# A change to a kernel

A Trainium2 kernel in raw Bass. Each change is traced through the code before it is run; then its result is given, and at the end why.

## The inputs

From the reference program:

~~~python
D_MODEL = 2048
BATCH = 1
SEQ = 256
DEPTH = 1
HG_HEADS = 8
HG_KDIM = 128
HG_VDIM = 128
HG_QF = HG_HEADS * HG_KDIM
HG_WIDTH = HG_HEADS * HG_VDIM
HG_CHUNK = 64
AT_HEADS = 16
AT_KV_HEADS = 2
AT_HEAD_DIM = 64
AT_GROUP = AT_HEADS // AT_KV_HEADS
AT_WIDTH = AT_HEADS * AT_HEAD_DIM
AT_KV_WIDTH = AT_KV_HEADS * AT_HEAD_DIM
WINDOW = 128
BLOCK = 128
D_FF = 4 * D_MODEL
EPS = 1e-6
SPLIT_SIZES = (HG_QF, HG_QF, HG_WIDTH, HG_WIDTH, AT_WIDTH, AT_KV_WIDTH, AT_KV_WIDTH, D_MODEL, D_MODEL)
D_IN = sum(SPLIT_SIZES)
N_DIFF_HEADS = 8
DIFF_QK_DIM = 64
DIFF_V_DIM = 2 * DIFF_QK_DIM
N_DSA_HEADS = 8
DSA_HEAD_DIM = 128
N_IDX_HEADS = 16
IDX_DIM = 64
INDEX_TOPK = 256
D_FF_2 = ((8 * D_MODEL // 3 + 255) // 256) * 256
ROPE_THETA = 500000.0
ROPE_FRACTION = 4
Q_BLOCK = 128
ADA_CHUNKS = 6
RMS_EPS = 1e-6
DIFF_Q = N_DIFF_HEADS * 2 * DIFF_QK_DIM
DIFF_K = N_DIFF_HEADS * 2 * DIFF_QK_DIM
DIFF_V = N_DIFF_HEADS * DIFF_V_DIM
DSA_Q = N_DSA_HEADS * DSA_HEAD_DIM
IDX_K = IDX_DIM
def setup_inputs(seed=0):
    out = dict(first_inputs(seed))
    for name, value in second_inputs(seed + 1).items():
        if name != "x":
            out[name + "_2"] = value
    return out
def setup_inputs(seed=0):
    import zlib
    import numpy as np
    out = dict(_drawn_inputs(seed))
    spreads = {}
    factors = {'q_norm': 3.48,
     'k_norm': 3.366,
     'sinks': 6.792,
     'g_attn_pre_2': 3.259,
     'g_attn_post_2': 4.676,
     'g_ffn_pre_2': 3.479,
     'g_ffn_post_2': 4.841,
     'lambda_q1_2': 64.0,
     'lambda_k1_2': 200.0,
     'lambda_q2_2': 4.103,
     'g_diff_sub_2': 5.543}
    for name, (base, spread) in spreads.items():
        noise = np.random.default_rng([zlib.crc32(name.encode()), seed]).standard_normal(out[name].shape)
        drawn = base * np.exp(spread * noise) if base else spread * noise
        out[name] = __import__('jax').numpy.asarray(drawn.astype(out[name].dtype))
    for name, factor in factors.items():
        out[name] = (out[name] * factor).astype(out[name].dtype)
    return out
~~~

## The kernel

This version passes the check below. Parts that the changes do not touch are left out, as marked.

~~~python
from contextlib import ExitStack
import numpy as np
import concourse.bass as bass
from concourse import mybir
F32 = mybir.dt.float32
F32R = mybir.dt.float32r
I32 = mybir.dt.int32
ACT = mybir.ActivationFunctionType
ALU = mybir.AluOpType
AX = mybir.AxisListType
P = 128
T = 256
D = 2048
ND = D // P
# ... lines 15 to 21 left out
Z_HQ, Z_HF, Z_HI, Z_HG, Z_AQ, Z_AK, Z_AV, Z_AK_RAW, Z_MIX = 0, 8, 16, 24, 32, 40, 42, 43, 32
Z_DQ, Z_DK, Z_DV, Z_SQ, Z_SK, Z_SV, Z_IQ, Z_IKW, Z_IK, Z_FF2 = 0, 8, 16, 24, 32, 33, 34, 42, 43, 32
C_NMIX, C_NFFN, C_GAPRE, C_GAPOST, C_GFPRE, C_GFPOST, C_C, C_LB, C_HG, C_GD, C_QN, C_KN = (
    0, 16, 32, 48, 64, 80, 96, 112, 120, 121, 122, 123)
NCOL = 124
HALF = 1024
KT_PANEL = 4
class Layer:
    def __init__(self, before, steps, wide=None):
# ... lines 31 to 70 left out
RAW_SLOTS = 4
PANEL_INC = 64
N_VECTORS = 14
N_SMALL = 10
def build(nc, x, norm_mix, w_in, lb_logits, hg_norm, q_norm, k_norm, sinks, w_hg_out, w_at_out,
# ... lines 76 to 84 left out
    with ctx:
# ... lines 86 to 92 left out
        turned_r = at("turned_r", [P, 2, P], F32, 96)
# ... lines 94 to 97 left out
        xin = at("xin", [P, 2, D], F32, 124)
        xn = at("xn", [P, 2, D], F32, 140)
# ... lines 100 to 102 left out
        te = at("te", [P, 4, T], F32, 172)
# ... lines 104 to 118 left out
        ident = at("ident", [P, P], F32, 199)
# ... lines 120 to 125 left out
        ones = at("ones", [P, P], F32, 200)
        rstd = at("rstd", [P, 2, T], F32, 200.5)
# ... lines 128 to 130 left out
        cols = at("cols", [P, NCOL + 96], F32, 203.5)
# ... lines 132 to 142 left out
        eps = sm_cols[:, 32:33]
# ... lines 144 to 151 left out
        x_sum, x_root = sm_cols[:, 60:62], sm_cols[:, 62:64]
# ... lines 153 to 180 left out
        gs = at("gs", [P, 2, 512], F32, 168)
# ... lines 182 to 196 left out
        ps = ctx.enter_context(nc.psum_tensor("ps", [P, 8, 512], F32))
        sems = {}
        def sem(name):
            if name not in sems:
                sems[name] = ctx.enter_context(nc.semaphore(name))
            return sems[name]
        raw_loaded = [sem(f"raw_loaded{i}") for i in range(RAW_SLOTS)]
        wh_ready, wl_ready, half_used = sem("wh_ready"), sem("wl_ready"), sem("half_used")
        tile_done, half_copied, tile_summed = sem("tile_done"), sem("half_copied"), sem("tile_summed")
        ada_loaded = [sem(f"ada_loaded{i}") for i in range(4)]
# ... lines 207 to 213 stand in the diff
            return v[:, k0:k0 + (kt or v.shape[1]), :]
        win, win2 = kview(w_in), kview(w_in_2)
        G_HG, G_AT = 5376, 5376 + D
        @block.sync
        def _(sp):
            slots = raw[:].rearrange("p s (k n) -> p s k n", k=KT_PANEL)
            def load(p, slot, parts):
                sp.wait_ge(wl_ready, 2 * p + 2)
                for n, (c0, width, src) in enumerate(parts):
                    inc = 16 if n < len(parts) - 1 else PANEL_INC - 16 * n
# ... lines 224 to 231 stand in the diff
                sp.dma_start(dst, src).then_inc(signal, 16)
            def small_arrays():
                small(rows1[:], b_ada_2[0].rearrange("(r p) -> r p", p=P), vectors_loaded)
                for c, v in ((C_NFFN, norm_ffn), (C_GAPRE, g_attn_pre_2),
# ... lines 236 to 238 left out
                    small(rows2[c:c + r.shape[0], :], r, vectors_loaded)
                for h in range(2):
                    small(rows2[C_QN:C_QN + 1, 64 * h:64 * h + 64], q_norm, vectors_loaded)
# ... lines 242 to 250 left out
                sp.dma_start(hmask[:], k_hmask).then_inc(sem("masks_loaded"), 16)
                sp.dma_start(scan1[:], k_scan).then_inc(sem("masks_loaded"), 16)
                assert list(loads.values()) == [N_VECTORS, N_SMALL], loads
            for i in range(0, 5):
                for s in range(2):
# ... lines 256 to 261 stand in the diff
            whg, wat = kview(w_hg_out), kview(w_at_out)
            for s in range(8):
                c0 = (G_HG, G_AT)[s % 2] + 512 * (s // 2)
                for k in range(4):
                    load(LG.panel + 4 * s + k, k, [(0, 512, ks(win, k)[:, :, c0:c0 + 512])])
            for q in range(4):
                for i, w in enumerate((whg, wat)):
# ... lines 269 to 321 left out
            for q in range(4):
                sp.wait_ge(sem("row_updated"), 8 + q + 1)
                sp.dma_start(out[0, 0:P, 512 * q:512 * q + 512], x_back[:, 0, 512 * q:512 * q + 512]
                             ).then_inc(sem("out_stored"), 16)
            sp.wait_ge(sem("out_stored"), 128)
# ... lines 327 to 358 left out
        def bank(t, n):
            return 4 * (t % 2) + n
        @block.tensor
        def _(pe):
            def step(p, dp, t, dt, tiles, rhs, panels=4, split=None, after={}):
                pe.wait_ge(tile_summed, 4 * (t + dt) + 4)
# ... lines 365 to 386 left out
            def across(a, p, panels, b, lhs, split=None, after={}, apart=0):
# ... lines 388 to 406 left out
                for h in range(last + 1 - apart):
# ... lines 408 to 410 left out
                    if h in after:
                        after[h]()
# ... lines 413 to 418 left out
            def from_hs(n, k):
                return hs[:, k, :]
# ... lines 421 to 427 stand in the diff
                                          start=True, stop=True)
                mm.then_inc(sem("norm_summed"), 1)
            def out_turn(q):
                pe.wait_ge(across_summed, 2 * q + 2)
                for i in range(2):
                    for a in range(2):
                        k = 4 * q + 2 * i + a
                        for t in range(2):
                            mm = nc.tensor.transpose(ps[:, (4, 6, 0, 2)[q] + i, a * T + t * P:a * T + (t + 1) * P],
                                                     x_rows[:, t, k * P:(k + 1) * P], ident[:])
                    mm.then_inc(sem("rows_turned"), 1)
            def rows_turn(f, j, tokens=(0, 1)):
                src, b = (a_rows, f_rows)[f], 4 * f + j % 4
                if j >= 4:
                    pe.wait_ge(sem("hs_value"), ND * f + 2 * (j - 4) + 2)
# ... lines 443 to 466 left out
            def pair_spreads(ns, banks, part=None):
                pe.wait_ge(sem("set_inverted"), PN_SETS.index(ns) + 1)
                for i, n in enumerate(ns):
                    if part is not None and n not in part:
                        continue
                    if i >= len(banks):
                        pe.wait_ge(sem("pair_normed"), n - len(banks) + 1)
                    for a in range(2):
                        c = P * (pair_norms[n][2] + a)
                        mm = nc.tensor.matmul(ps[:, banks[i % len(banks)], a * T:(a + 1) * T],
# ... lines 477 to 493 stand in the diff
                nc.tensor.transpose(ps[:, 4, P:P + NCOL], rows2[:], ident[0:NCOL, 0:NCOL]
# ... lines 495 to 506 stand in the diff
            for s in range(2, 4):
                step(4 * s, 0, s, 0, FULL, from_hs)
            for d in range(2):
                pe.wait_ge(tile_summed, 20 + 4 * d)
                across(d, 16 + 4 * d, 4, 4 * d, normed_part)
            for s in range(6, 10):
                if s < 8:
                    pe.wait_ge(sem("v_ready"), 2 * s - 10)
                step(4 * s, 0, s - 2, 0, FULL, from_hs)
            def query_sums():
                pe.wait_ge(tile_summed, 4 * 9 + 4)
# ... lines 518 to 534 left out
            def hg_states(h):
# ... lines 536 to 538 left out
                else:
                    pe.wait_ge(sem("v_ready"), 4)
# ... lines 541 to 593 left out
            def swa_mix(u):
                g, heads = unit_heads(u)
                pe.wait_ge(sem("v_ready"), 5)
                pe.wait_ge(SWA["pt_ready"], 2 * (u + 1))
                for j, m in enumerate(heads):
                    dst = ps[half(m), 6, 0:T]
# ... lines 600 to 605 left out
            def heads_of_first(n):
# ... lines 607 to 623 left out
                if n == 25:
                    pe.wait_ge(sem("v_ready"), 5)
# ... lines 626 to 636 left out
            for s in range(8):
                if s < 2:
                    pe.wait_ge(tile_summed, 4 * LY.step + 4 + 4 * s)
                else:
                    pe.wait_ge(sem("gate_copied"), 2 * s - 2)
                across(2 + s, LG.panel + 4 * s, 4, (2, 0)[s % 2], normed_part,
                       after={h: heads_of_first_after(8 * s + h) for h in range(8)})
# ... lines 644 to 659 left out
            for q in range(4):
                if q == 1:
                    pe.wait_ge(sem("gate_copied"), 16)
                if q >= 2:
                    pe.wait_ge(sem("hs_lo"), ND * FILL_MIXED + 4 * q - 4)
# ... lines 665 to 671 left out
            for d in range(4):
                if d in (0, 2):
                    pe.wait_ge(sem("hs_lo"), ND * FILL_MIXED + (12, 16)[d // 2])
                across(18 + d, L4.panel + 4 * d, 4, (4, 6, 0, 2)[d], mixed_part,
                       split=(sem("hs_lo"), ND * FILL_MIXED) if d == 0 else None,
                       after={2: out_turn_after(d - 1) if d else mixed_turn_after(3)})
            def ffn_chunk(c):
                t = LF1.step + 4 * c
                for s in range(4):
                    if s < 2:
                        pe.wait_ge(across_summed, 8 * c + 4 + 4 * s)
# ... lines 683 to 689 stand in the diff
                pe.wait_ge(tile_summed, 4 * (t + 4) + 4)
                for d in range(4):
                    if d == 2:
                        pe.wait_ge(tile_summed, 4 * (t + 4) + 8)
# ... lines 694 to 698 left out
            def index_prepare():
                pe.wait_ge(tile_summed, 4 * L8B.step + 8)
# ... lines 701 to 707 left out
            def index_scores(i):
                if i == 0:
                    pe.wait_ge(sem("rope_done"), 6)
                    pe.wait_ge(sem("v_ready"), 7)
# ... lines 712 to 766 left out
            def diff_mix(u):
                pe.wait_ge(DIFF["pt_ready"], u + 1)
                pe.wait_ge(sem("v_ready"), 9 if u < 4 else 11)
# ... lines 770 to 800 left out
            step(L7.panel, 0, L7.step, 0, FULL, from_hs, split=(sem("hs_lo"), ND * FILL_A),
                 after={h: turn_after(0, 3 + h) for h in range(5)})
            step(L7.panel + 4, 0, L7.step + 1, 0, FULL, from_hs)
            step(L7.panel + 8, 0, L7.step + 2, 0, FULL[:2] + [(2 * P, 80)], from_hs)
            def narrow_step(i):
                p = L7N.panel + 4 * i
                if i == 0:
                    pe.wait_ge(tile_summed, 4 * L8B.step + 4)
# ... lines 809 to 836 left out
            for d in range(2):
                pe.wait_ge(sem("proj_copied"), 22 + 2 * d)
                across(38 + d, L7V.panel + 4 * d, 4, 2 * d, values_part,
                       after={h: heads_after(72 + 8 * d + h) for h in range(8)})
            pe.wait_ge(sem("hs_lo"), ND * FILL_ATT + 8)
            for s in range(4):
                if s < 2:
                    pe.wait_ge(sem("v_ready"), 9 + 2 * s)
                else:
                    pe.wait_ge(across_copied, 2 * s - 2)
                across(40 + s, L8A.panel + 2 * s, 2, 2 * (s % 2), dsa_part,
                       after={h: heads_after(88 + 4 * s + h) for h in range(4)})
            for s in range(4):
# ... lines 850 to 853 left out
                across(44 + s, L8B.panel + 2 * s, 2, 2 * s, diff_part,
                       split=(sem("hs_lo"), ND * FILL_ATT + 8) if s == 0 else None, apart=4 if s == 3 else 0)
            rows_turns(1)
            ff2_lo = sem("ff2_lo")
            for c in range(3):
# ... lines 859 to 861 left out
                for s in range(steps):
# ... lines 863 to 870 left out
                    step(up + 4 * s, 0, t + s, 0, FULL, from_hs, split=(sem("hs_lo"), ND * FILL_F) if first else None,
                         after={h: turn_after(1, 3 + h) for h in range(5)} if first else {})
                pe.wait_ge(tile_summed, 4 * (t + steps) + 4)
                for d in range(4):
                    if d == 2:
                        pe.wait_ge(tile_summed, 4 * (t + steps) + 8)
# ... lines 877 to 879 left out
        def _(act):
            def feed(h, dp):
# ... lines 882 to 888 stand in the diff
                                     ).then_inc(wh_ready, 1)
                at_half = h + 2 * dp - 4
# ... lines 891 to 912 left out
            def copy_halves(t, dt, p_end, dp, widths=(P, P, P, P)):
                last = len(widths) - 1
                for n, m in enumerate(widths):
# ... lines 916 to 919 left out
                    act.wait_ge(tile_summed, 4 * (t + dt) + n + 5)
                    nc.scalar.activation(te[0:m, n, :], ps[0:m, bank(t, n), T:2 * T], ACT.Copy
                                         ).then_inc(half_copied, 1 if n < 3 and n < last else 4 - n)
# ... lines 923 to 953 left out
            def hs_high(f, j):
                for k in (2 * j, 2 * j + 1):
                    act.wait_ge(sem("hs_value"), ND * f + k + 1)
                    nc.scalar.activation(hs[:, k, 0:T], ts[:, k % 4, :], ACT.Copy).then_inc(sem("hs_hi"), 1)
# ... lines 958 to 972 left out
            def pair_roots(ns, b):
# ... lines 974 to 976 left out
                nc.scalar.activation(rstd[0:20, 1, :], ps[0:20, b, 0:T], ACT.Sqrt, bias=eps[0:20, :],
                                     scale=1.0 / 64).then_inc(sem("set_rooted"), 1)
# ... lines 979 to 995 stand in the diff
                    k = 2 * j + a
                    nc.scalar.activation(hs[:, k, 0:T], ps[:, 4 + j % 4, a * T:(a + 1) * T], ACT.Copy,
                                         scale=cols[:, C_NMIX + k:C_NMIX + k + 1]).then_inc(sem("hs_hi"), 1)
            act.wait_ge(sem("cols_ready"), 1)
# ... lines 1000 to 1002 left out
            def setup_funcs():
                act.wait_ge(sem("setup_values"), 1)
                nc.scalar.activation(csil, cols[:, C_C:C_C + ND], ACT.Silu).then_inc(sem("setup_funcs"), 1)
                nc.scalar.activation(lbc, lbc, ACT.Exp).then_inc(sem("setup_funcs"), 1)
                nc.scalar.activation(lame, lamd, ACT.Exp).then_inc(sem("setup_funcs"), 1)
            def trig_table(w):
# ... lines 1009 to 1012 left out
                nc.scalar.activation(trig[:, w, 0, :], trig[:, w, 0, :], ACT.Sin, bias=half_pi, scale=-1.0
                                     ).then_inc(sem("trig_made"), 1)
            for s in range(2):
                for h in range(8):
# ... lines 1017 to 1023 stand in the diff
                        nc.scalar.activation(bada, ps[:, 4, 0:96], ACT.Copy).then_inc(sem("cols_ready"), 1)
                        act.dma_start(dup[:], k_dup).then_inc(sem("masks_loaded"), 16)
# ... lines 1026 to 1037 left out
            def hg_values(d):
                for i in range(2):
                    if i == 0:
                        act.wait_ge(across_done, d + 1)
# ... lines 1042 to 1049 stand in the diff
                hg_values(d)
            def hg_exps(lo, n, shifted):
                b = slice(lo % 4, lo % 4 + n)
                act.wait_ge(sem("hg_shifted"), shifted)
                nc.scalar.activation(eb[:, b, :], ea[:, b, :], ACT.Exp, scale=-1.0).then_inc(sem("hg_exp"), 1)
                nc.scalar.activation(ec[:, b, :], cum[:, lo:lo + n, :], ACT.Exp).then_inc(sem("hg_exp"), 1)
                nc.scalar.activation(ea[:, b, :], ea[:, b, :], ACT.Exp).then_inc(sem("hg_exp"), 1)
                nc.scalar.activation(ed[:, b, :], ed[:, b, :], ACT.Exp, scale=-1.0).then_inc(sem("hg_exp"), 1)
            def func(t0, fn, steps):
                act.wait_ge(tile_summed, 4 * steps + 8)
                nc.scalar.activation(z[:, t0:t0 + 8, :], z[:, t0:t0 + 8, :], fn).then_inc(sem("hg_func"), 1)
            for s in range(6, 11):
                for h in range(8):
# ... lines 1063 to 1080 left out
                    if (s, h) == (10, 1):
                        act.wait_ge(tile_summed, 4 * 7 + 12)
# ... lines 1083 to 1093 left out
            def keys_out(t0, n, count, b):
                act.wait_ge(sem("keys_doubled"), count)
                nc.scalar.activation(z[:, t0:t0 + n, :], ps[:, b, 0:n * T].rearrange("p (a t) -> p a t", a=n),
                                     ACT.Copy).then_inc(sem("keys_ready"), 1)
            def hg_token(h):
# ... lines 1099 to 1101 left out
                nc.scalar.activation(tok[:, h % 2, :, :], ps[:, 4, 0:T].rearrange("p (a c) -> p a c", a=2),
                                     ACT.Copy).then_inc(sem("hg_tok"), 1)
# ... lines 1104 to 1121 left out
            def swa_high(u):
                act.wait_ge(sem("ohg_lo"), 8)
                act.wait_ge(SWA["mixed"], 2 * (u + 1))
                nc.scalar.activation(oat[:, u, 0:T], ps[:, 6, 0:T], ACT.Copy).then_inc(SWA["out_hi"], 1)
            def heads_of_first(n):
# ... lines 1127 to 1139 left out
                if n == 24:
                    act.wait_ge(sem("v_turned"), 1)
                    nc.scalar.activation(vt1[:], ps[:, 7, 0:2 * P].rearrange("p (a c) -> p a c", a=2), ACT.Copy
                                         ).then_inc(sem("v_ready"), 1)
                if n == 28:
                    for h in range(8):
                        act.wait_ge(sem("hg_gated"), h // 2 + 1)
                        nc.scalar.activation(ohg[:, h, 0:T], z[:, Z_HI + h, :], ACT.Copy).then_inc(sem("ohg_hi"), 1)
# ... lines 1148 to 1153 left out
            def gates_out(s):
                if s:
                    act.wait_ge(sem("gate_stored"), 16 * s)
                for i in range(2):
                    if i == 0:
# ... lines 1159 to 1165 stand in the diff
            def gates_back(q):
                act.wait_ge(sem("gate_stored"), 128 if q else 32)
                if q:
# ... lines 1169 to 1202 left out
            def hidden(c):
                for s in range(4):
                    p, t = LF1.panel + 4 * s, LF1.step + 4 * c + s
                    for h in range(8):
                        feed(2 * p + h + 4, 32 * c)
                        if (c, s) == (0, 0):
                            if h == 1:
                                row_squares(R_OUT, x_rows, 3, across_summed, 6, junk=unused_out)
                            if h == 2:
# ... lines 1212 to 1218 stand in the diff
                    for n in range(4):
                        act.wait_ge(sem("ff_value"), 16 * c + 4 * s + n + 1)
                        nc.scalar.activation(ff[:, 4 * s + n, 0:T], ts[:, n, :], ACT.Copy
# ... lines 1222 to 1249 left out
            def rope_roll(r):
                t0, n, w = ropes[r]
                act.wait_ge(sem("rolled_clear"), 1)
                if r < 4:
                    act.wait_ge(tile_summed, 4 * (L7.step + r // 2) + 12)
                elif r == 4:
                    act.wait_ge(tile_summed, 4 * L8B.step + 8)
# ... lines 1257 to 1291 left out
            def diff_pt(u):
# ... lines 1293 to 1296 left out
                nc.scalar.activation(pt1[:, u % 2, :], ps[:, 6, 0:3 * P], ACT.Copy).then_inc(DIFF["pt_ready"], 1)
# ... lines 1298 to 1304 left out
            def heads_of_second(n):
                if n == 25:
# ... lines 1307 to 1309 left out
                                         ).then_inc(sem("v_ready"), 1)
                    nc.scalar.activation(iw, ps[:, 6, 2 * P:2 * P + 32].rearrange("p (a c) -> p a c", a=2), ACT.Copy,
                                         scale=1.0 / 32).then_inc(sem("v_ready"), 1)
# ... lines 1313 to 1324 left out
                    act.wait_ge(sem("hs_lo"), ND * FILL_ATT + 8)
# ... lines 1326 to 1390 left out
                                         ).then_inc(sem("v_ready"), 1)
# ... lines 1392 to 1431 left out
            def gated(p, t, u):
# ... lines 1433 to 1440 left out
                for n in range(2):
                    act.wait_ge(sem("ff2_value"), u[0] + u[1] + n + 1)
                    nc.scalar.activation(ff[:, u[1] + n, 0:T], ts[:, 2 + n, :], ACT.Copy).then_inc(sem("ff2_hi"), 1)
# ... lines 1444 to 1478 left out
        def _(dve):
            chain = [0]
            def link(ins):
                chain[0] += 1
                ins.then_inc(sem("dve_chain"), 1)
                dve.wait_ge(sem("dve_chain"), chain[0])
                return ins
# ... lines 1486 to 1499 left out
            def ada_add(chunk, k):
# ... lines 1501 to 1504 left out
                else:
                    dve.wait_ge(ada_used, 16 * chunk + k + 4)
                    ins = nc.vector.scalar_tensor_tensor(out=ada_acc[:], in0=ada_ring[k % 4], scalar=csil[:, k:k + 1],
                                                         in1=ada_acc[:], op0=ALU.mult, op1=ALU.add)
                ins.then_inc(ada_used, 1)
            def ada_fold(chunk):
# ... lines 1511 to 1514 left out
                nc.vector.tensor_reduce(ada_part[:].rearrange("p i j -> p j i"),
                                        ada_turned[:].rearrange("p (j i c) -> p j i c", i=4, c=32), AX.X, ALU.add
                                        ).then_inc(ada_folded, 1)
            def ada_close(chunk):
                dve.wait_ge(ada_back, 64 * (chunk + 1))
                sums = mod[:, 8 * chunk:8 * chunk + 8]
                link(nc.vector.tensor_reduce(sums, ada_quarters[:].rearrange("p r j -> p j r"), AX.X, ALU.add))
                nc.vector.tensor_tensor(sums, sums, bada[:, 8 * chunk:8 * chunk + 8], ALU.add).then_inc(ada_read, 1)
            def total(t, dt, n, dst, m=P, inc=1):
# ... lines 1524 to 1529 stand in the diff
                for k in range(4 * q, 4 * q + 4):
                    dve.wait_ge(sem("hs_hi"), ND * FILL_FFN + k + 1)
                    nc.vector.scalar_tensor_tensor(
                        out=hs[:, k, T:2 * T], in0=ps[:, (4, 5, 6, 7, 0, 1, 2, 3)[k // 2], k % 2 * T:k % 2 * T + T],
                        scalar=cols[:, C_NFFN + k:C_NFFN + k + 1], in1=hs[:, k, 0:T],
                        op0=ALU.mult, op1=ALU.subtract).then_inc(sem("hs_lo"), 1)
# ... lines 1536 to 1546 left out
            def hs_low(fill, j):
                for k in (2 * j, 2 * j + 1):
                    dve.wait_ge(sem("hs_hi"), ND * fill + k + 1)
                    nc.vector.tensor_tensor(hs[:, k, T:2 * T], ts[:, k % 4, :], hs[:, k, 0:T], ALU.subtract
                                            ).then_inc(sem("hs_lo"), 1)
            def row_add(a, p_end, b, dst, src, d, r):
# ... lines 1553 to 1557 left out
                nc.vector.tensor_tensor(dst[:, r, c], src[:, r, c], ps[:, b + r, :], ALU.add).then_inc(across_summed, 1)
# ... lines 1559 to 1565 left out
            def rows_reduce(i, squares, tokens=slice(0, 2)):
                dve.wait_ge(sem("row_squared"), squares)
                nc.vector.tensor_reduce(row_sum[i][:, tokens], row_sq[i].rearrange("p (r d) -> p r d", r=2)[:, tokens, :],
                                        AX.X, ALU.add).then_inc(sem("row_reduced"), 1)
# ... lines 1570 to 1573 left out
            FILLS = [(R_A, x_rows, a_rows, a1, mod[:, 0:ND], FILL_A), (R_F, x_back, f_rows, a2, mod[:, 48:48 + ND], FILL_F)]
            def rows_normed(f, q, r):
                i, src, dst, _, _, _ = FILLS[f]
# ... lines 1577 to 1579 left out
            def rows_value(f, j):
                _, _, _, gain, shift, fill = FILLS[f]
                dve.wait_ge(sem("rows_turned"), 8 * f + j + 9)
                for k in (2 * j, 2 * j + 1):
                    if k >= 4:
                        dve.wait_ge(sem("hs_lo"), ND * fill + k - 3)
# ... lines 1586 to 1624 left out
            nc.vector.memset(ones[:], 1.0).then_inc(sem("consts_set"), 1)
            nc.vector.memset(eps, EPS).then_inc(sem("consts_set"), 1)
            nc.vector.memset(half_pi, float(np.pi / 2)).then_inc(sem("consts_set"), 1)
            nc.vector.memset(m8[:, 0, 0:2], 0.0).then_inc(wl_ready, 2 * RAW_SLOTS)
            nc.vector.memset(m8[:, 0, 2:4], 0.0).then_inc(half_used, WH_SLOTS)
# ... lines 1630 to 1642 stand in the diff
                    k = 2 * j + a
# ... lines 1644 to 1657 stand in the diff
                dve.wait_ge(small_loaded, 16 * N_SMALL)
                dve.wait_ge(sem("cols_ready"), 3)
                link(nc.vector.tensor_tensor(lbc, cols[:, C_LB:C_LB + 8], cols[:, C_LB:C_LB + 8], ALU.subtract))
                link(nc.vector.tensor_tensor(lam_in[:, 0, :], lam_in[:, 0, :], lam_in[:, 1, :], ALU.mult))
                link(nc.vector.tensor_tensor(lam_in[:, 1, :], lam_in[:, 2, :], lam_in[:, 3, :], ALU.mult))
                link(nc.vector.tensor_reduce(lamd, lam_in[:, 0:2, :], AX.X, ALU.add))
                link(nc.vector.tensor_scalar(gdiff, feat(C_GD), 1.0 - lam_init, None, ALU.mult))
# ... lines 1665 to 1681 left out
            def angles(w):
                if w:
                    dve.wait_ge(sem("angle_ready"), 1)
                link(nc.vector.tensor_copy(ang[:], posi[:]))
                link(nc.vector.tensor_scalar(ang[:], ang[:], invf[:, w:w + 1], None, ALU.mult))
                link(nc.vector.tensor_scalar(rnd[:], ang[:], float(1 / two_pi), magic, ALU.mult, ALU.add))
                link(nc.vector.tensor_scalar(rnd[:], rnd[:], -magic, None, ALU.add))
                for c in parts:
                    link(nc.vector.scalar_tensor_tensor(out=ang[:], in0=rnd[:], scalar=-c, in1=ang[:],
                                                        op0=ALU.mult, op1=ALU.add))
                if w:
                    dve.wait_ge(sem("trig_made"), 3)
# ... lines 1694 to 1706 stand in the diff
                        setup_second()
                    if s == 1 and h in (1, 5):
                        angles(h // 4)
# ... lines 1710 to 1733 left out
            def hg_products(h):
                for dst, src in ((ed, Z_HF), (eb, Z_HF), (ea, Z_HQ), (ec, Z_HQ)):
                    if dst is ec:
                        dve.wait_ge(sem("hg_decay"), max(1, h - 2))
                    nc.vector.tensor_tensor(dst[:, h % 4, :], dst[:, h % 4, :], z[:, src + h, :], ALU.mult
                                            ).then_inc(sem("hg_prepared"), 1)
# ... lines 1740 to 1747 stand in the diff
                        for j in range(8):
                            f = z[:, Z_HF + j, :]
                            nc.vector.tensor_scalar(f, f, omlb[:, j:j + 1], lbc[:, j:j + 1], ALU.mult, ALU.add
                                                    ).then_inc(sem("hg_forget"), 1)
                    if (s, h) == (7, 2):
                        dve.wait_ge(sem("hg_func"), 3)
                        k8 = z[:, Z_HF:Z_HF + 8, :]
                        nc.vector.tensor_scalar(k8, k8, -1.0, 1.0, ALU.mult, ALU.add).then_inc(sem("hg_key"), 1)
# ... lines 1756 to 1769 left out
                    if (s, h) == (9, 0):
                        link(nc.vector.memset(factors[:].bitcast(F32), 0.0))
# ... lines 1772 to 1779 stand in the diff
                    dve.wait_ge(sem("hg_mixed"), h - 1)
                nc.vector.copy_predicated(att[:, h % 2, :], hmask[:], ps[:, 5, 0:T]).then_inc(sem("hg_att"), 1)
            def hg_advance(h):
                dve.wait_ge(sem("hg_kv"), 2 * h + 2)
                for c in range(3):
# ... lines 1785 to 1787 left out
                    else:
                        dve.wait_ge(sem("hg_state"), 3 * h + c)
                        ins = nc.vector.scalar_tensor_tensor(
# ... lines 1791 to 1889 left out
            def mixed_low(q):
                for k in range(4 * q, 4 * q + 4):
                    dve.wait_ge(sem("hs_hi"), ND * FILL_MIXED + k // 2 * 2 + 2)
                    nc.vector.tensor_tensor(hs[:, k, T:2 * T],
                                            ps[:, (4, 0)[q % 2] + k % 4 // 2, k % 2 * T:k % 2 * T + T], hs[:, k, 0:T],
                                            ALU.subtract).then_inc(sem("hs_lo"), 1)
# ... lines 1896 to 1916 left out
            def ffn_up(c):
                for s in range(4):
                    p, t = LF1.panel + 4 * s, LF1.step + 4 * c + s
                    u = 4 * s
                    for h in range(8):
# ... lines 1922 to 1924 left out
                        if (c, s, h) == (0, 0, 2):
                            rows_reduce(R_OUT, 8 * R_OUT + 8)
                            rows_invert(R_OUT, 1)
                            for i in range(2):
                                nc.vector.tensor_scalar(turned_r[:, i, :], ident[:], row_root[R_OUT][:, i:i + 1], None,
                                                        ALU.mult).then_inc(sem("row_diagonal"), 1)
# ... lines 1931 to 1945 stand in the diff
                    for n in range(4):
                        dve.wait_ge(sem("ff_hi"), 16 * c + u + n + 1)
# ... lines 1948 to 1988 left out
            def rope_add(r):
                t0, n, _ = ropes[r]
                dve.wait_ge(sem("rope_cos"), r + 1)
                nc.vector.tensor_tensor(z[:, t0:t0 + n, :], z[:, t0:t0 + n, :], ts[:, 2 * (r % 2):2 * (r % 2) + n, :],
                                        ALU.add).then_inc(sem("rope_done"), 1)
            def index_add(i):
                dve.wait_ge(sem("idx_relu"), i + 1)
                for qt in range(2):
                    if i:
                        dve.wait_ge(sem("idx_added"), 2 * i + qt - 1)
                    nc.vector.scalar_tensor_tensor(out=sc[:, QT[qt]], in0=rl[:, i % 4, QT[qt]],
                                                   scalar=iw[:, qt, i:i + 1], in1=sc[:, QT[qt]],
                                                   op0=ALU.mult, op1=ALU.add).then_inc(sem("idx_added"), 1)
# ... lines 2002 to 2068 left out
                                            ).then_inc(sem("hs_lo"), 1)
# ... lines 2070 to 2084 left out
                    dve.wait_ge(sem("v_ready"), 7)
# ... lines 2086 to 2276 left out
~~~

## The check

Each version is built for the chip and then run in the instruction-level simulator with its race detector on. The run must end, and the outputs must be finite and agree with the reference within bounds. A version can fail by a data race, a semaphore race, a deadlock, NaN or inf, wrong values, a read of memory that it has not written, or a refusal by the build. The simulator fills memory that was never written with NaN and refuses most reads of bytes that still belong to an earlier tile.

## Change 1, to the kernel above

~~~diff
--- before.py
+++ after.py
@@ -207,7 +207,7 @@
         across_done, across_copied, across_summed = sem("across_done"), sem("across_copied"), sem("across_summed")
         ada_used, ada_folded, ada_read = sem("ada_used"), sem("ada_folded"), sem("ada_read")
         ada_spilled, ada_back = sem("ada_spilled"), sem("ada_back")
-        vectors_loaded, small_loaded, x_loaded = sem("vectors_loaded"), sem("small_loaded"), [sem("x_loaded0"), sem("x_loaded1")]
+        vectors_loaded, small_loaded, x_loaded = sem("vectors_loaded"), sem("small_loaded"), [sem(f"x_loaded{q}") for q in range(4)]
         block = ctx.enter_context(nc.Block())
         def kview(w, k0=0, kt=None):
             v = w[0].rearrange("(k p) n -> p k n", p=P)
@@ -224,8 +224,6 @@
                     sp.dma_start(slots[:, slot, :, c0:c0 + width], src).then_inc(raw_loaded[slot], inc)
             def ks(v, k):
                 return v[:, KT_PANEL * k:KT_PANEL * (k + 1)]
-            for t in range(2):
-                sp.dma_start(xin[:, t, :], x[0, t * P:(t + 1) * P, :]).then_inc(x_loaded[t], 16)
             loads = {vectors_loaded: 0, small_loaded: 0}
             def small(dst, src, signal=small_loaded):
                 loads[signal] += 1
@@ -256,6 +254,10 @@
                     if (i, s) == (0, 1):
                         small_arrays()
                     for k in range(4):
+                        if (i, s, k) == (0, 0, 0):
+                            sp.dma_start(slots[:, 0, 0:2, :], win[:, 0:2, 0:512]).then_inc(sem("first_loaded"), 16)
+                            sp.dma_start(slots[:, 0, 2:4, :], win[:, 2:4, 0:512]).then_inc(raw_loaded[0], PANEL_INC)
+                            continue
                         load(8 * i + 4 * s + k, k, [(0, 512, win[:, 4 * k:4 * k + 4, bass.ds(1024 * i + 512 * s, 512)])])
             for k in range(4):
                 load(40 + k, k, [(0, 256, ks(win, k)[:, :, 5120:5376])])
@@ -421,7 +423,7 @@
             def ff_part(k, c0):
                 return ff[:, k, c0:c0 + P]
             def factors_across():
-                pe.wait_ge(sem("row_diagonal"), 2)
+                pe.wait_ge(sem("row_diagonal"), 4)
                 pe.wait_ge(sem("hs_lo"), ND * FILL_FFN + 12)
                 for i in range(2):
                     mm = nc.tensor.matmul(ps[:, bank(LF1.step + 1, 0), i * P:(i + 1) * P], ones[:], turned_r[:, i, :],
@@ -477,17 +479,24 @@
                                               spread[:, c:c + P], factors[:], start=True, stop=True)
                     mm.then_inc(sem("pair_spread"), 1)
             def first_turn(j):
-                pe.wait_ge(sem("x_normed"), 2 * (j // 2) + 2)
+                pe.wait_ge(x_loaded[j // 2], 16)
                 if j >= 4:
                     pe.wait_ge(sem("hs_lo"), 2 * (j - 4) + 2)
                 for a in range(2):
                     for t in range(2):
                         mm = nc.tensor.transpose(ps[:, 4 + j % 4, a * T + t * P:a * T + (t + 1) * P],
-                                                 xn[:, t, (2 * j + a) * P:(2 * j + a + 1) * P], ident[:])
+                                                 xin[:, t, (2 * j + a) * P:(2 * j + a + 1) * P], ident[:])
                 mm.then_inc(sem("xn_turned"), 1)
             def first_turn_after(j):
                 return lambda: first_turn(j)
+            def factors_of_x():
+                pe.wait_ge(sem("row_diagonal"), 2)
+                pe.wait_ge(sem("hs_lo"), 12)
+                for i in range(2):
+                    mm = nc.tensor.matmul(ps[:, 5, i * P:(i + 1) * P], ones[:], turned_r[:, i, :], start=True, stop=True)
+                mm.then_inc(sem("norm_summed"), 1)
             def vectors_turn():
+                factors_of_x()
                 pe.wait_ge(vectors_loaded, 16 * N_VECTORS)
                 pe.wait_ge(sem("hs_lo"), 10)
                 nc.tensor.transpose(ps[:, 4, 0:96], rows1[:], ident[0:96, 0:96])
@@ -495,12 +504,13 @@
                                     ).then_inc(sem("vectors_turned"), 1)
             pe.wait_ge(sem("ident_loaded"), 32)
             nc.tensor.transpose(ps[:, 3, 0:ND], rows2[0:ND, :], ident[0:ND, 0:ND]).then_inc(sem("vectors_turned"), 1)
-            for j in range(4):
-                first_turn(j)
+            first_turn(0)
+            first_turn(1)
             step(0, 0, 0, 0, FULL, from_hs, split=(sem("hs_lo"), 0),
-                 after=dict([(h, first_turn_after(4 + h)) for h in range(4)] + [(5, vectors_turn)]))
+                 after=dict([(h, first_turn_after(2 + h)) for h in range(6)] + [(6, vectors_turn)]))
             pe.wait_ge(sem("hs_lo"), ND)
             pe.wait_ge(sem("cols_ready"), 3)
+            pe.wait_ge(sem("rooted"), 1)
             step(4, 0, 1, 0, FULL, from_hs)
             def normed_part(k, c0):
                 return hs[:, k, c0:c0 + P]
@@ -683,7 +693,7 @@
                     if (c, s) == (0, 0):
                         pe.wait_ge(sem("hs_lo"), ND * FILL_FFN + 8)
                     if (c, s) == (0, 1):
-                        pe.wait_ge(sem("rooted"), 1)
+                        pe.wait_ge(sem("rooted"), 2)
                     step(LF1.panel + 4 * s, 32 * c, t + s, 0, FULL, from_hs,
                          split=(sem("hs_lo"), ND * FILL_FFN) if (c, s) == (0, 0) else None,
                          after={1: out_turn_after(3), 4: factors_across} if (c, s) == (0, 0) else {})
@@ -882,7 +892,9 @@
                 if h >= N_HALVES:
                     return
                 slot, q = (h // 2) % RAW_SLOTS, h % 2
-                if q == 0:
+                if h == 0:
+                    act.wait_ge(sem("first_loaded"), 16)
+                elif q == 0 or h == 1:
                     act.wait_ge(raw_loaded[slot], PANEL_INC * (h // 8 + 1) + PANEL_INC // 4 * dp)
                 act.wait_ge(half_used, h + 2 * dp + 1)
                 nc.scalar.activation(wh[:, h % WH_SLOTS, :], raw[:, slot, HALF * q:HALF * (q + 1)], ACT.Copy
@@ -979,17 +991,22 @@
             act.dma_start(ident[:], k_ident).then_inc(sem("ident_loaded"), 16)
             act.dma_start(rows2[C_NMIX:C_NMIX + ND, :], norm_mix.rearrange("a (r p) -> (a r) p", p=P)
                           ).then_inc(sem("ident_loaded"), 16)
+            x_tokens = x[0].rearrange("(t p) d -> p t d", t=2)
+            for q in range(4):
+                act.dma_start(xin[:, :, 512 * q:512 * q + 512], x_tokens[:, :, 512 * q:512 * q + 512]
+                              ).then_inc(x_loaded[q], 16)
             act.wait_ge(sem("consts_set"), 3)
             nc.scalar.activation(m8[:, 1, 4:5], eps, ACT.Sqrt)
-            for t in range(2):
-                act.wait_ge(x_loaded[t], 16)
+            act.wait_ge(sem("vectors_turned"), 1)
+            nc.scalar.activation(cols[:, 0:ND], ps[:, 3, 0:ND], ACT.Copy).then_inc(sem("cols_ready"), 1)
+            def x_square(t):
+                for q in range(4):
+                    act.wait_ge(x_loaded[q], 16)
                 nc.scalar.activation(xn[:, t, :], xin[:, t, :], ACT.Square, accum_out=x_sum[:, t:t + 1]
                                      ).then_inc(sem("x_squared"), 1)
-                if t == 0:
-                    act.wait_ge(sem("vectors_turned"), 1)
-                    nc.scalar.activation(cols[:, 0:ND], ps[:, 3, 0:ND], ACT.Copy).then_inc(sem("cols_ready"), 1)
-            act.wait_ge(sem("x_squared"), 2)
-            nc.scalar.activation(x_root, x_sum, ACT.Sqrt, bias=eps, scale=1.0 / D).then_inc(sem("x_rooted"), 1)
+                if t:
+                    act.wait_ge(sem("x_squared"), 2)
+                    nc.scalar.activation(x_root, x_sum, ACT.Sqrt, bias=eps, scale=1.0 / D).then_inc(sem("x_rooted"), 1)
             def first_high(j):
                 act.wait_ge(sem("xn_turned"), j + 1)
                 for a in range(2):
@@ -1017,7 +1034,11 @@
                     feed(8 * s + h + 4, 0)
                     if s == 0 and h < 4:
                         first_high(4 + h)
+                    if s == 0 and h in (4, 5):
+                        x_square(h - 4)
                     if (s, h) == (0, 6):
+                        act.wait_ge(sem("norm_summed"), 1)
+                        nc.scalar.activation(rstd[:, 0, :], ps[:, 5, 0:T], ACT.Copy).then_inc(sem("rooted"), 1)
                         act.wait_ge(sem("vectors_turned"), 2)
                         nc.scalar.activation(cols[:, ND:NCOL], ps[:, 4, P + ND:P + NCOL], ACT.Copy
                                              ).then_inc(sem("cols_ready"), 1)
@@ -1042,8 +1063,9 @@
                     else:
                         act.wait_ge(half_used, 8 * (5 + d) + 4)
                     nc.scalar.activation(z[:, Z_HI + 4 * d:Z_HI + 4 * d + 4, i * P:(i + 1) * P],
-                                         ps[:, 4 * d + i, :].rearrange("p (h c) -> p h c", h=4), ACT.Copy
-                                         ).then_inc(sem("v_ready"), 1)
+                                         ps[:, 4 * d + i, :].rearrange("p (h c) -> p h c", h=4), ACT.Copy,
+                                         scale=x_root[:, i:i + 1]).then_inc(sem("v_ready"), 1)
+            act.wait_ge(sem("x_rooted"), 2)
             for d in range(2):
                 for h in range(8):
                     feed(32 + 8 * d + h + 4, 0)
@@ -1159,7 +1181,7 @@
                         act.wait_ge(across_done, s + 3)
                     else:
                         act.wait_ge(half_used, 2 * (LG.panel + 4 * s) + 12)
-                    nc.scalar.activation(gs[:, i, :], ps[:, (2, 0)[s % 2] + i, :], ACT.Copy
+                    nc.scalar.activation(gs[:, i, :], ps[:, (2, 0)[s % 2] + i, :], ACT.Copy, scale=x_root[:, i:i + 1]
                                          ).then_inc(sem("gate_copied"), 1)
                 act.wait_ge(sem("gate_copied"), 2 * s + 2)
                 act.dma_start(gate_spill[s], gs[:].rearrange("p i c -> p (i c)")).then_inc(sem("gate_stored"), 16)
@@ -1212,7 +1234,7 @@
                                 ffn_high(3)
                                 row_roots(R_OUT, 1)
                             if h == 5:
-                                act.wait_ge(sem("norm_summed"), 1)
+                                act.wait_ge(sem("norm_summed"), 2)
                                 nc.scalar.activation(rstd[:, 0, :], ps[:, bank(LF1.step + 1, 0), 0:T], ACT.Copy
                                                      ).then_inc(sem("rooted"), 1)
                     copy_halves(t, 0, p + 4, 32 * c)
@@ -1524,6 +1546,16 @@
                 dve.wait_ge(half_copied, 4 * (t + dt) + n + 1)
                 nc.vector.tensor_tensor(dst, ps[0:m, bank(t, n), 0:T], te[0:m, n, :], ALU.add
                                         ).then_inc(tile_summed, inc)
+            def totals_of_x(t, tiles):
+                for n, dst in enumerate(tiles):
+                    dve.wait_ge(half_copied, 4 * t + n + 1)
+                    nc.vector.tensor_tensor(dst, ps[:, bank(t, n), 0:T], te[:, n, :], ALU.add).then_inc(sem("dve_part"), 1)
+                if t == 0:
+                    dve.wait_ge(sem("rooted"), 1)
+                for n, dst in enumerate(tiles):
+                    dve.wait_ge(sem("dve_part"), 4 * t + n + 1)
+                    nc.vector.tensor_tensor(dst, dst, rstd[:, 0, :], ALU.mult
+                                            ).then_inc(tile_summed, 1 if n < len(tiles) - 1 else 4 - n)
             def summed(t, dt, n):
                 dve.wait_ge(tile_summed, 4 * (t + dt) + n + 9)
             def ffn_low(q):
@@ -1630,13 +1662,13 @@
             nc.vector.memset(m8[:, 0, 4:6], 0.0).then_inc(tile_summed, 8)
             nc.vector.memset(m8[:, 0, 6:8], 0.0).then_inc(ada_used, 4)
             nc.vector.memset(m8[:, 1, 0:2], 0.0).then_inc(ada_folded, 1)
-            dve.wait_ge(sem("x_rooted"), 1)
-            link(nc.vector.reciprocal(x_root, x_root))
-            def first_normed(q):
-                c = slice(512 * q, 512 * q + 512)
-                for t in range(2):
-                    nc.vector.tensor_scalar(xn[:, t, c], xin[:, t, c], x_root[:, t:t + 1], None, ALU.mult
-                                            ).then_inc(sem("x_normed"), 1)
+            def x_invert():
+                dve.wait_ge(sem("x_rooted"), 1)
+                nc.vector.reciprocal(x_root, x_root).then_inc(sem("x_rooted"), 1)
+                dve.wait_ge(sem("x_rooted"), 2)
+                for i in range(2):
+                    nc.vector.tensor_scalar(turned_r[:, i, :], ident[:], x_root[:, i:i + 1], None, ALU.mult
+                                            ).then_inc(sem("row_diagonal"), 1)
             def first_low(j):
                 dve.wait_ge(sem("hs_hi"), 2 * j + 2)
                 for a in range(2):
@@ -1644,14 +1676,8 @@
                     nc.vector.scalar_tensor_tensor(out=hs[:, k, T:2 * T], in0=ps[:, 4 + j % 4, a * T:(a + 1) * T],
                                                    scalar=cols[:, C_NMIX + k:C_NMIX + k + 1], in1=hs[:, k, 0:T],
                                                    op0=ALU.mult, op1=ALU.subtract).then_inc(sem("hs_lo"), 1)
-            first_normed(0)
-            first_normed(1)
             for h in range(4):
                 feed(h, 0)
-                if h == 2:
-                    first_normed(2)
-                if h == 3:
-                    first_normed(3)
                 first_low(h)
             lam_init = 0.8 - 0.6 * float(np.exp(-0.3 * 0))
             def setup_first():
@@ -1694,13 +1720,14 @@
                 nc.vector.tensor_scalar(red[:], ang[:], 3.1415925, -3.1415925, ALU.min, ALU.max
                                         ).then_inc(sem("angle_ready"), 1)
             def to_z(i, s, t):
-                for n in range(4):
-                    total(t, 2 * i, n, z[:, 8 * i + 4 * s + n, :])
+                totals_of_x(t, [z[:, 8 * i + 4 * s + n, :] for n in range(4)])
             for s in range(2):
                 for h in range(8):
                     feed(8 * s + h + 4, 0)
                     if s == 0 and h < 4:
                         first_low(4 + h)
+                    if (s, h) == (0, 5):
+                        x_invert()
                     if (s, h) == (1, 0):
                         setup_first()
                     if (s, h) == (1, 2):
@@ -1740,8 +1767,7 @@
             for s in range(6, 11):
                 for h in range(8):
                     if (s, h) == (10, 5):
-                        total(8, 0, 0, z[:, Z_AK_RAW, :])
-                        total(8, 0, 1, z[:, Z_AV, :], inc=3)
+                        totals_of_x(8, [z[:, Z_AK_RAW, :], z[:, Z_AV, :]])
                     feed(8 * s + h + 4, 0)
                     if (s, h) == (6, 3):
                         dve.wait_ge(sem("hg_func"), 1)
@@ -1772,8 +1798,7 @@
                     if (s, h) == (10, 4):
                         pair_invert(PN_Q)
                 if s < 10:
-                    for n in range(4):
-                        total(s - 2, 0, n, z[:, 4 * s + n, :])
+                    totals_of_x(s - 2, [z[:, 4 * s + n, :] for n in range(4)])
             def hg_mask(h):
                 dve.wait_ge(sem("hg_scored"), h + 1)
                 if h >= 2:
@@ -1931,15 +1956,15 @@
                         if (c, s, h) == (0, 0, 3):
                             ffn_low(3)
                         if (c, s, h) == (0, 0, 6):
-                            dve.wait_ge(sem("rooted"), 1)
+                            dve.wait_ge(sem("rooted"), 2)
                     for n in range(4):
                         total(t, 0, n, ts[:, n, :])
                     for n in range(4):
                         summed(t, 0, n)
                         nc.vector.tensor_tensor(ts[:, n, :], ts[:, n, :], rstd[:, 0, :], ALU.mult
-                                                ).then_inc(sem("ff_normed"), 1)
+                                                ).then_inc(sem("dve_part"), 1)
                     for n in range(4):
-                        dve.wait_ge(sem("ff_normed"), 16 * c + u + n + 1)
+                        dve.wait_ge(sem("dve_part"), 34 + 16 * c + u + n + 1)
                         nc.vector.scalar_tensor_tensor(out=ts[:, n, :], in0=ts[:, n, :], scalar=0.0,
                                                        in1=ts[:, n, :], op0=ALU.max, op1=ALU.mult
                                                        ).then_inc(sem("ff_value"), 1)
~~~

### Trace

1. The hunks, in order.
   - `x_loaded` grows to four semaphores.
   - SP no longer loads `xin`. Panel 0 is now two DMAs, signalling `first_loaded` and `raw_loaded[0]`.
   - `factors_across` waits for `row_diagonal` 4.
   - `first_turn` transposes raw `xin`. New `factors_of_x` writes PSUM bank 5.
   - PE makes two turns first and six inside step 0. Step 1 waits `rooted` 1.
   - The FFN waits become `rooted` 2 and `norm_summed` 2.
   - ACT `feed` waits differ for h = 0 and 1. ACT loads x in four column quarters.
   - `x_square` moves to (0,4) and (0,5). `rstd[:, 0, :]` is filled at (0,6).
   - `hg_values` and `gates_out` scale by `x_root`.
   - `totals_of_x` replaces `total` in the first projection. `ff_normed` becomes `dve_part`, offset 34.
   - `x_invert` replaces the early reciprocal and `first_normed`.

2. Panel 0. Is a half read before it lands? The DMA to `slots[:, 0, 0:2, :]` covers 2 x 512 = 1024 elements, which is HALF, and half 0 waits `first_loaded` 16. Half 1 waits `raw_loaded[0]` for 64 x 1 + 0, met by the second DMA's PANEL_INC = 64. The Trainium skill's DMA page says that an increment that is a larger multiple of 16 is completed by the sequencer adding the excess, which alone could make an intermediate value mean little; the wait here is for the full 64. The skipped `wl_ready` wait asked for 2, and the preset gives 8. Panel 4 needs `wl_ready` 10, so halves 0 and 1 are both consumed before slot 0 reloads. Closed.

3. x loads. Turn j reads columns 256j to 256j+255, quarter j//2: turn 7 reads 1792 to 2047, quarter 3. The wait `x_loaded[j // 2]` matches. `x_square` waits all four quarters. Each semaphore has one DMA, so no mixed counts.

4. Step 0 order: can PE starve itself? Half h consumes tiles 2h and 2h+1, thus turn h. Turns 0 and 1 precede half 0; the `after` entries give turn 2 at h=0, 3 at h=1, up to 7 at h=5. Half 7 finds turn 7 made. Turn 4 reuses bank 4 and waits `hs_lo` 2; turn 7 waits 8. ACT's first four feeds and `first_high` calls stand in left-out lines; DVE's loop prints `feed(h, 0)` then `first_low(h)`. If ACT interleaves likewise, turn 2 depends on half 0 and its x quarter, and half 0 depends on feed 0 and tiles 0 and 1. No cycle is visible.

5. The new factor chain. ACT at (0,5) runs `feed(9)`, then the second square and the square root, giving `x_rooted` 1. DVE at (0,5) inverts (2), waits 2, then writes `turned_r`, `row_diagonal` 2. PE at h=6 waits for that and `hs_lo` 12. Could ACT be blocked in `feed(9)`? It asks `half_used` 10; with four `wh` slots that is halves 0 to 5 used, all before the h=6 entry. WH_SLOTS is left out, but the four-feed lead suggests at least four. ACT's `norm_summed` wait at (0,6) is served by this PE call, which needs no later feed. `vectors_turn` then waits only loads and `hs_lo` 10. No deadlock shows.

6. Banks. Bank 5 last held turn 5; its DVE reads end at `hs_lo` 12, which the matmul awaits, and `first_low(5)` itself awaits ACT's copy. ACT reads bank 5 into `rstd` and raises `rooted` to 1; step 1, on banks 4 to 7, waits `rooted` 1. Step 0 uses banks 0 to 3. Bank 3's early column copy precedes every `first_high` on ACT through `cols_ready`. No collision.

7. Early operands. Is `ones` written before PE reads it? ACT waited `consts_set` 3 before its square root, and that reaches PE through `x_rooted` and `row_diagonal`. `ident` reaches DVE through `ident_loaded`, `xn_turned` and `hs_hi`. `x_sum` is read after `x_squared` 2. The operands are the dtypes and engines of `factors_across`.

8. Memory reuse. `turned_r` at 96 KiB is now live early; what shares it is left out. If z does, its DVE writes follow `half_copied`, issued by ACT after `norm_summed` 1, so PE's read is past; ACT's `hg_values` comes later still. `xn` is scratch written until (0,5); DVE waits `x_rooted` there before the setup functions. Other aliases of `xin`, `xn`, `rstd[:, 0, :]` and the `x_root` columns stand in unseen lines; the printed `pair_roots` uses `rstd` index 1.

9. `totals_of_x`. For t=0: `half_copied` 1 to 4, `dve_part` 1 to 4, `rooted` 1, then multiplies raise `tile_summed` from 8 to 12. For t=7: `dve_part` 29 to 32. For t=8, two tiles: parts 33 and 34, increments 1 and 3. The FFN offset 34 agrees, and its first wait is 35. ACT rewrites `te[n]` for step t at `tile_summed` 4t+n+5, equal to 8 + 4(t-1) + n + 1: previous tile finished. The signal only moved later, so PE bank reuse stays safe.

10. The dropped `dt`. Old `to_z` used `total(t, 2 * i, n, ...)`; the new call ignores 2i. With i=1 and a relative t, the waits would be stale. The calls are left out; PE prints `step(4*s, 0, s, 0, ...)` for s = 2 and 3, absolute steps with dt 0, and the 34 fits absolute t. With i=0 and t=s the two forms coincide. Not decided by printed lines, but nothing shows a mismatch.

11. Arithmetic. Raw x times the norm gain feeds `hs`; the per-token factor commutes with the matmul. Feature-major tiles have tokens on the free axis and use `rstd[:, 0, :]`, the column sums of a diagonal. Token-major results (`hg_values`, all eight `gates_out`) use `x_root[:, i:i+1]`, after ACT waits `x_rooted` 2. Steps 0 to 8, the two value passes and the gates cover every projection of `hs` before it is refilled.

12. Later counts: `row_diagonal` 2 to 4, `norm_summed` 1 to 2, `rooted` 1 to 2; PE, ACT and DVE all have the new values. Each pair of increments is ordered by the chain between.

13. The riskiest access is the bank 5 matmul with early `turned_r`; `hs_lo` 12, `row_diagonal` 2 and step 1's `rooted` 1 close it. The remaining exposure is hidden aliasing and the hidden `to_z` calls. The forecast is a pass.

Verdict before the run: it passes the check (chance of passing: 77 in 100).

### Result

The version failed with a data race.

~~~text
PsumBankConflict: PSUM bank conflict (core 0): DVE READ(ps) and the earlier Activation READ(ps) both use PSUM bank 0, partitions 0-31, and nothing orders them: the earlier instruction is Activation instruction #77 and engine DVE is only synchronized with Activation instructions through #76.
Prior Instruction I-15645 : ACT Activation wait:S[tile_summed]>=13 out=[dt.float32@te_63_set:[[1024, 128], [1, 256]]] in=[dt.float32@ps_set+256:[[4096, 128], [1, 256]], 0, 1, 0] func=ActivationFunctionType.Copy  update:S[half_copied]++1
Current Instruction I-20288 : DVE TensorTensor wait:S[half_copied]>=1 out=[dt.float32@z_57_set+2048:[[12288, 128], [1, 256]]] in=[dt.float32@ps_set:[[4096, 128], [1, 256]], dt.float32@te_63_set:[[1024, 128], [1, 256]]] op=AluOpType.add  update:S[dve_part]++1
~~~

## Trying a fix

Step 10 found it. DVE's output `z_57_set+2048` is tile 8, so `i` is 1 and `s` 0, yet DVE waits `half_copied` 1, hence `t` is 0. Activation's `tile_summed` 13 is step 2's first copy. The absolute step, `t + 2 * i`, must be restored in `to_z`.

~~~diff
--- before.py
+++ after.py
@@ -1721,5 +1721,5 @@
                                         ).then_inc(sem("angle_ready"), 1)
             def to_z(i, s, t):
-                totals_of_x(t, [z[:, 8 * i + 4 * s + n, :] for n in range(4)])
+                totals_of_x(t + 2 * i, [z[:, 8 * i + 4 * s + n, :] for n in range(4)])
             for s in range(2):
                 for h in range(8):
~~~

For `i` = 1 and `t` = 0 the waits become `half_copied` 9 to 12 and `dve_part` 9 to 12, matching the additions issued so far; the banks keep their parity. For `i` = 0 nothing changes, and `rooted` is still awaited before the first multiply. The totals stay at 34. The new risk is low; what remains is a second fault in left-out aliases of `turned_r`, `xin` or `x_root`, reached only now. A pass is likely. Chance of passing: 82 in 100.

The patched version passed the check.

The run confirms that the absolute step in `to_z` cures the fault. The restored `half_copied` waits are those of the kernel before the change; the `dve_part` waits belong to the change and now carry the right counts. The calls of `to_z` are left out: the message gives `i` = 1 and `t` = 0 for one of them, and the other trips are inferred and fit the pass. The patched version was not run on a chip. Nothing of the change is given up, and the other printed `totals_of_x` calls already name absolute steps. "Step 10 found it" says too much: the step raised the question, then wrote "nothing shows a mismatch". The second fault feared in the forecast did not appear.

## Why change 1 failed

The deciding rule is that a count of at least 1 is already met by step 0, so it orders nothing after step 2's copies; the wait must ask for that step's own count or a later one, unless some other chain gives the same order. The Trainium skill's PSUM page gives the other half: two engines reading one bank and quadrant at once collide.

Before the change, the `2 * i` in `total(t, 2 * i, n, ...)` supplied the right count. A chip would be exposed as well (not run): the same stale wait lets DVE read `te` before ACT has written it.

The trace in hindsight. Step 10 raised the right question and then let it go: "Not decided by printed lines, but nothing shows a mismatch." It leaned on t being an absolute step number.

The removed line argues against that. The old wait was `4 * (t + dt) + n + 1` with dt = `2 * i`. Tiles 8 to 11, which `Z_HF` = 8 needs, come from step 2 in `step(4 * s, 0, s, 0, FULL, from_hs)`. With i = 1 the old wait names step 2 only if t = 0; t = 2 would have waited for 17, the count of step 4. An i that is always 0 would make the parameter idle. The offset 34 settles nothing, because the number of `dve_part` increments is the same either way.

Step 9 ran t = 0, 7 and 8 by hand and no trip with i = 1, so its statement "The signal only moved later, so PE bank reuse stays safe" holds only for trips with the right t; with the stale waits `tile_summed` can rise before ACT's copies of that step are made. Step 13 therefore ranked the bank 5 matmul above the place that failed, while the patched version passes with that matmul untouched.

To carry over. When a helper with a step offset is replaced by one without it, put the second trip's indices into both the old and the new wait formula; if the counts differ, the new wait may be met by an earlier step.
